# A change to a kernel

A Trainium2 kernel in raw Bass. Each change is traced through the code before it is run; then its result is given, and at the end why.

## The inputs

From the reference program:

~~~python
D_MODEL = 1024
BATCH = 1
SEQ = 512
DEPTH = 1
CHUNK = 64
Q_BLOCK = 128
FOX_HEADS = 8
FOX_HEAD_DIM = 64
FOX_WIDTH = FOX_HEADS * FOX_HEAD_DIM
GLA_HEADS = 4
GLA_KEY_DIM = 128
GLA_VAL_DIM = 256
GLA_QK_WIDTH = GLA_HEADS * GLA_KEY_DIM
GLA_V_WIDTH = GLA_HEADS * GLA_VAL_DIM
GLA_GATE_RANK = 16
GLA_GATE_TEMP = 16.0
GLA_NORM_EPS = 1e-5
PEER_HEADS = 8
PEER_N_KEYS = 128
PEER_N_EXPERTS = PEER_N_KEYS * PEER_N_KEYS
PEER_QUERY_DIM = 256
PEER_HALF = PEER_QUERY_DIM // 2
PEER_TOPK = 16
PEER_TOKEN_BLOCK = 128
ALPHA = (2.0 * DEPTH) ** 0.25
BETA = (8.0 * DEPTH) ** -0.25
LN_EPS = 1e-5
IN_SPLIT_SIZES = (FOX_WIDTH, FOX_WIDTH, FOX_WIDTH, FOX_HEADS,
                  GLA_QK_WIDTH, GLA_QK_WIDTH, GLA_V_WIDTH, GLA_V_WIDTH, GLA_GATE_RANK,
                  D_MODEL, D_MODEL)
IN_WIDTH = sum(IN_SPLIT_SIZES)
IN_SPLIT_POINTS = tuple(int(v) for v in np.cumsum(IN_SPLIT_SIZES)[:-1])
kernel_name = "hybrid_fox_gla_peer_block"
_drawn_inputs = setup_inputs
def setup_inputs(seed: int = 0) -> dict:
    key = jax.random.key(seed)
    ks = jax.random.split(key, 17)
    f32 = jnp.float32
    nrm = lambda k, shape: jax.random.normal(k, shape, f32)
    L = DEPTH
    return {
        "x": nrm(ks[0], (BATCH, SEQ, D_MODEL)),
        "w_in": nrm(ks[1], (L, D_MODEL, IN_WIDTH)) * D_MODEL ** -0.5,
        "fox_f_bias": 3.0 + 0.5 * nrm(ks[2], (L, FOX_HEADS)),
        "gla_gate_up": nrm(ks[3], (L, GLA_GATE_RANK, GLA_QK_WIDTH)) * GLA_GATE_RANK ** -0.5,
        "gla_gate_bias": 0.1 * nrm(ks[4], (L, GLA_QK_WIDTH)),
        "gla_norm_gain": 1.0 + 0.02 * nrm(ks[5], (L, GLA_HEADS, GLA_VAL_DIM)),
        "w_out_fox": nrm(ks[6], (L, FOX_WIDTH, D_MODEL)) * FOX_WIDTH ** -0.5,
        "w_out_gla": nrm(ks[7], (L, GLA_V_WIDTH, D_MODEL)) * GLA_V_WIDTH ** -0.5,
        "w_out": nrm(ks[8], (L, D_MODEL, D_MODEL)) * (D_MODEL ** -0.5 * BETA),
        "ln1_gain": 1.0 + 0.02 * nrm(ks[9], (L, D_MODEL)),
        "ln1_bias": 0.02 * nrm(ks[10], (L, D_MODEL)),
        "peer_w_query": nrm(ks[11], (L, D_MODEL, PEER_HEADS, PEER_QUERY_DIM)) * D_MODEL ** -0.5,
        "peer_sub_keys": nrm(ks[12], (L, PEER_HEADS, 2, PEER_N_KEYS, PEER_HALF)) * PEER_HALF ** -0.5,
        "peer_expert_u": nrm(ks[13], (L, PEER_N_EXPERTS, D_MODEL)) * D_MODEL ** -0.5,
        "peer_expert_v": nrm(ks[14], (L, PEER_N_EXPERTS, D_MODEL)) * BETA,
        "ln2_gain": 1.0 + 0.02 * nrm(ks[15], (L, D_MODEL)),
        "ln2_bias": 0.02 * nrm(ks[16], (L, D_MODEL)),
    }
def setup_inputs(seed=0):
    import zlib
    import numpy as np
    out = dict(_drawn_inputs(seed))
    spreads = {}
    factors = {'gla_norm_gain': 3.729, 'ln2_gain': 2.862, 'ln2_bias': 2.858}
    for name, (base, spread) in spreads.items():
        noise = np.random.default_rng([zlib.crc32(name.encode()), seed]).standard_normal(out[name].shape)
        drawn = base * np.exp(spread * noise) if base else spread * noise
        out[name] = __import__('jax').numpy.asarray(drawn.astype(out[name].dtype))
    for name, factor in factors.items():
        out[name] = (out[name] * factor).astype(out[name].dtype)
    return out
~~~

## The kernel

This version passes the check below. Parts that the changes do not touch are left out, as marked.

~~~python
from contextlib import ExitStack
import concourse.bass as bass
from concourse import mybir
ALU = mybir.AluOpType
ACT = mybir.ActivationFunctionType
AX = mybir.AxisListType
F32 = mybir.dt.float32
F32R = mybir.dt.float32r
BF16 = mybir.dt.bfloat16
U32 = mybir.dt.uint32
P = 128
D = 1024
S = 512
KC = D // P
TB = S // P
# ... lines 16 to 22 left out
PH = 8
NKEY = 128
TOPK = 16
HP = 2 * PH
# ... lines 27 to 30 left out
QW = 1024
RING = 8
STAGE = 4
UNIT = 4
NUNIT = NKEY // UNIT
KIB = 1024
NPICK = PH * TOPK
ND = S - P
GB = 32
GT = 4
NGB = ND // GB
# ... lines 42 to 85 stand in the diff
        def at(name, shape, dt, kib):
            return nc.alloc_sbuf_tensor_at(name, shape, dt, offset=origin + int(kib * KIB))
        stage = at("stage", [P, STAGE, QW], F32, 0)
        w_hi = at("w_hi", [P, RING, QW], F32R, 16)
        w_lo = at("w_lo", [P, RING, QW], F32R, 48)
        x_hi = at("x_hi", [P, KC, S], F32R, 80)
        x_lo = at("x_lo", [P, KC, S], F32R, 96)
        Q = 112
        small_sb = at("small_sb", [P, KC, SMALL], F32, Q + 0)
        glrT = at("glrT", [GRANK + 1, S], F32, Q + 1.5)
        gate_up_sb = at("gate_up_sb", [GRANK + 1, GH * GK], F32, Q + 3.5)
        xT_raw = at("xT_raw", [P, KC, S], F32, Q + 48)
        f_hi = at("f_hi", [P, 4, S], F32R, Q + 0)
        f_lo = at("f_lo", [P, 4, S], F32R, Q + 8)
        fqT = at("fqT", [P, 4, S], F32, Q + 16)
        fkT = at("fkT", [P, 4, S], F32, Q + 24)
# ... lines 102 to 115 left out
        x1 = at("x1", [P, TB, D], F32, Q + 0)
        acc0 = at("acc0", [P, D], F32, Q + 16)
# ... lines 118 to 121 left out
        score = [at(f"score{t}", [P, HP, NKEY], F32, q) for t, q in enumerate((Q + 60, Q + 20, Q + 28, Q + 36))]
        cand = at("cand", [P, PH, TOPK * TOPK], F32, Q + 68)
        pick_keys = at("pick_keys", [P, 2, ND], BF16, Q + 76)
        gate_parts = at("gate_parts", [P, 3, ND], BF16, Q + 77.5)
        gat = at("gat", [P, GATHER, D], F32, Q + 44)
# ... lines 127 to 137 left out
        E = Q + 80
# ... lines 139 to 142 left out
        iota_n = at("iota_n", [P, NKEY], F32, E + 1.5)
        tiny = at("tiny", [P, 256], F32, E + 2)
        head_sel_raw = at("head_sel_raw", [FH, FH, P], F32, Q + 8)
        head_sel = at("head_sel", [FH, FH, P], F32R, E + 3)
        cum_hi = at("cum_hi", [FH, S], F32R, Q + 6)
        cum_lo = at("cum_lo", [FH, S], F32R, Q + 14)
        gla_gain_sb = at("gla_gain_sb", [P, D], F32, E + 3)
        cum = at("cum", [FH, S], F32, E + 7)
        logf = at("logf", [FH, S], F32, E + 9)
        logf2 = at("logf2", [FH, S], F32, E + 11)
        zero_row = at("zero_row", [FH, S], F32, Q + 72)
        tmp = at("tmp", [P, 2, S], F32, E + 9)
        pT = at("pT", [P, 2, S], F32, E + 9)
        top_v = at("top_v", [P, HP, TOPK], F32, E + 3)
        top_i = at("top_i", [P, HP, TOPK], U32, E + 4)
        top_if = at("top_if", [P, HP, TOPK], F32, E + 5)
        best = at("best", [P, PH, TOPK], F32, E + 6)
        pos = at("pos", [P, PH, TOPK], U32, E + 6.5)
# ... lines 161 to 170 stand in the diff
        etot = tiny[:, 80:112].rearrange("p (h c) -> p h c", h=GH)
        negmax = tiny[:, 112:144]
        psums = tiny[:, 144:176]
        recips = tiny[:, 176:208]
        chunk_ind = tiny[:, 208:210]
        eps_col = tiny[:, 210:211]
        mv = tiny[:, 212:220].rearrange("p (t s) -> p t s", t=TB)
        sd = tiny[:, 220:224]
        f_bias = tiny[0:FH, 224:225]
        g0 = tiny[:, 64:64 + NPICK]
        gsum = tiny[:, 232:240]
        grec = tiny[:, 240:248]
        bank = [ctx.enter_context(nc.psum_tensor(f"bank{i}", [P, 512], F32)) for i in range(8)]
        fox_bank = [bank[0], bank[1], bank[2], bank[7]]
        def sem(name):
            return ctx.enter_context(nc.semaphore(name))
        landed = [sem(f"landed{i}") for i in range(STAGE)]
        hi_done, split_done, quarter_used = sem("hi_done"), sem("split_done"), sem("quarter_used")
        const_made, pool_step = sem("const_made"), sem("pool_step")
        xt_in = [sem(f"xt_in{i}") for i in range(4)]
        small_in, gate_up_in, bias_in, gla_gain_in, gain_in = sem("small_in"), sem("gate_up_in"), sem("bias_in"), sem("gla_gain_in"), sem("gain_in")
        xt_hi, xt_split = sem("xt_hi"), sem("xt_split")
        sel_ready = sem("sel_ready")
        small_done, glr_ready, ff_ready, cum_ready = sem("small_done"), sem("glr_ready"), sem("ff_ready"), sem("cum_ready")
        aux_done, proj_evac = sem("aux_done"), sem("proj_evac")
        la_ready, kdec_ready = sem("la_ready"), sem("kdec_ready")
        fox_logits, fox_max, fox_exp, fox_norm = sem("fox_logits"), sem("fox_max"), sem("fox_exp"), sem("fox_norm")
        fox_turned, fox_pT, fox_pv, fox_hi, fox_split = sem("fox_turned"), sem("fox_pT"), sem("fox_pv"), sem("fox_hi"), sem("fox_split")
        kv_done, state_done, o_read, o_evac = sem("kv_done"), sem("state_done"), sem("o_read"), sem("o_evac")
        rms_sqrt, silu_ready, o_gated = sem("rms_sqrt"), sem("silu_ready"), sem("o_gated")
        wout_done = sem("wout_done")
        oT_done, oT_hi, oT_split = sem("oT_done"), sem("oT_hi"), sem("oT_split")
        sig_ready, merged, m_hi_done, m_split = sem("sig_ready"), sem("merged"), sem("m_hi_done"), sem("m_split")
        x_in, ln_var, ln_sqrt, x1_ready, acc_ready = sem("x_in"), sem("ln_var"), sem("ln_sqrt"), sem("x1_ready"), sem("acc_ready")
        x1T_done, x1T_hi, x1T_split = sem("x1T_done"), sem("x1T_hi"), sem("x1T_split")
        q_evac, keys_in = sem("q_evac"), sem("keys_in")
        sc_done, sc_evac = sem("sc_done"), sem("sc_evac")
# ... lines 208 to 214 stand in the diff
        gates_in = [sem("gates_in_a"), sem("gates_in_b")]
        act_in = [sem("act_in_a"), sem("act_in_b")]
        gelu_done, wt_mul, wt_hi_done, wt_done = sem("gelu_done"), sem("wt_mul"), sem("wt_hi_done"), sem("wt_done")
        ffn_done = sem("ffn_done")
        ln2_in, ln2_var, ln2_sqrt, y_ready, y_out = sem("ln2_in"), sem("ln2_var"), sem("ln2_sqrt"), sem("y_ready"), sem("y_out")
        act_step, dve_step = sem("act_step"), sem("dve_step")
        n_proj = 9 * 4
        first_merge = n_proj
        first_wout = first_merge + 4 * KC
# ... lines 224 to 231 stand in the diff
        def wait_product(eng, name, r):
            if name in AUX:
                eng.wait_ge(aux_done, 4 * AUX.index(name) + r + 1)
# ... lines 235 to 246 stand in the diff
            load_x(0)
            load_x(1)
            m = 0
            for n in range(first_expert):
# ... lines 251 to 258 left out
            for k in range(NKEY):
                load(first_expert + k, expert_uT[k])
            for k in range(NKEY):
                load(first_value + k, expert_v[k])
            for t in range(TB):
                sp.wait_ge(y_ready, t + 1)
                sp.dma_start(out[t * P:(t + 1) * P, :], acc0[:] if t == 0 else x1[:, t, :]).then_inc(y_out, 16)
            sp.wait_ge(y_out, 16 * TB)
        @block.gpsimd
        def _(pool):
            steps = [0]
            def step(ins):
                steps[0] += 1
                ins.then_inc(pool_step, 1)
                pool.wait_ge(pool_step, steps[0])
# ... lines 274 to 281 left out
            step(nc.gpsimd.affine_select(out=ident[:], in_=ident[:], compare_op=ALU.not_equal, fill=1.0, base=0,
                                         pattern=[[-1, P]], channel_multiplier=1))
            step(nc.gpsimd.affine_select(out=ident_b[:], in_=ident_b[:], compare_op=ALU.not_equal, fill=1.0, base=0,
                                         pattern=[[-1, P]], channel_multiplier=1))
            step(nc.gpsimd.affine_select(out=mask_b[:], in_=mask_b[:], compare_op=ALU.is_ge, fill=NEG, base=0,
                                         pattern=[[-1, P]], channel_multiplier=1))
            step(nc.gpsimd.affine_select(out=later[:], in_=later[:], compare_op=ALU.is_ge, fill=0.0, base=-1,
                                         pattern=[[-1, P]], channel_multiplier=1))
            step(nc.gpsimd.memset(later[CHUNK:P, 0:CHUNK], 0.0))
            step(nc.gpsimd.memset(chunk_ind[0:CHUNK, 0:1], 1.0))
# ... lines 292 to 324 stand in the diff
            def mm3(dst, l_hi, l_lo, r_hi, r_lo, first, last):
                mm(dst, l_lo, r_hi, start=first, stop=False)
                mm(dst, l_hi, r_lo, start=False, stop=False)
                return mm(dst, l_hi, r_hi, start=False, stop=last)
            quarter = [0]
            def columns(dst, a_hi, a_lo, kc=KC):
                n = quarter[0]
                pe.wait_ge(split_done, n + 1)
                s = n % RING
                for k in range(kc):
                    c = slice(k * P, (k + 1) * P)
                    ins = mm3(dst, w_hi[:, s, c], w_lo[:, s, c], a_hi[:, k, :], a_lo[:, k, :], k == 0, k == kc - 1)
                quarter[0] += 1
                return ins.then_inc(quarter_used, 1)
            def rows(dsts, a_hi, a_lo):
                for q in range(4):
                    n = quarter[0]
                    pe.wait_ge(split_done, n + 1)
# ... lines 343 to 477 left out
            for t in range(TB):
                r = slice(t * P, (t + 1) * P)
                for half in range(2):
                    for k in range(KC):
                        n = first_wout + 4 * half + k // 2
                        if t == 0:
                            pe.wait_ge(split_done, n + 1)
# ... lines 485 to 497 left out
            for c in range(HP):
                if c >= 4:
                    pe.wait_ge(q_evac, c - 3)
                columns(bank[4 + c % 4][:], x_hi, x_lo)
            pe.wait_ge(q_evac, HP)
            pe.wait_ge(keys_in, 16)
            def key_scores(t):
                for g in range(4):
# ... lines 506 to 508 left out
                        hp = 4 * g + j
                        ins = mm(bank[4 + g][:, j * P:(j + 1) * P], qT[:, t, hp, :], keys[:, hp, :],
                                 start=True, stop=True)
                    ins.then_inc(sc_done, 1)
# ... lines 513 to 524 stand in the diff
                pe.wait_ge(picks_ready, t)
                if t >= 2:
                    pe.wait_ge(picks_evac, t - 1)
# ... lines 528 to 544 left out
            for tile in range(NKEY):
                if tile in TURN_AT:
                    turn_picks(TURN_AT[tile])
                score_tile(tile)
                for g in range(groups_by(tile - 1), groups_by(tile)):
                    gate_group(g)
            def value_part(v, b, half):
                n = first_value + v
                s, w = n % RING, v % WT
                r, c = slice((b - 1) * P, b * P), slice(half * 512, half * 512 + 512)
                return mm3(bank[2 * b + half][:], wt_hi[:, w, r], wt_lo[:, w, r], w_hi[:, s, c], w_lo[:, s, c],
                           v == 0, v == NKEY - 1)
# ... lines 557 to 569 stand in the diff
                    for v in range(NKEY - TAIL_TILES, NKEY):
                        ins = value_part(v, b, half)
                    ins.then_inc(ffn_done, 1)
        @block.scalar
        def _(sc):
            act_f = nc.scalar.activation
            steps = [0]
            def step(ins):
                steps[0] += 1
                ins.then_inc(act_step, 1)
                sc.wait_ge(act_step, steps[0])
            next_hi = [0]
            def round_quarter(n, slot, width, land, free):
                sc.wait_ge(landed[slot % STAGE], land)
                if free is not None:
                    sc.wait_ge(quarter_used, free)
                act_f(w_hi[:, slot, 0:width], stage[:, slot % STAGE, 0:width], ACT.Copy).then_inc(hi_done, 1)
# ... lines 587 to 596 left out
            for k in range(KC):
# ... lines 598 to 601 left out
                act_f(x_hi[:, k, :], xT_raw[:, k, :], ACT.Copy).then_inc(xt_hi, 1)
# ... lines 603 to 655 left out
            for i in range(NS + 5):
                if i < NS:
# ... lines 658 to 661 left out
                    act_f(probs[:, i % 4, 0:w], fox_bank[i % 4][:, 0:w], ACT.Exp, bias=negmax[:, i:i + 1],
                          accum_out=psums[:, i:i + 1]).then_inc(fox_exp, 1)
# ... lines 664 to 675 left out
            for t in range(TB):
# ... lines 677 to 679 left out
                for half in range(2):
                    b = bank[4 + 2 * (t % 2) + half]
                    act_f(o[:, t, half * 512:half * 512 + 512], b[:], ACT.Copy)
                    for j in range(2):
                        ins = act_f(tmp[:, half, j * GV:(j + 1) * GV], b[:, j * GV:(j + 1) * GV], ACT.Square,
                                    accum_out=ss[:, 4 * t + 2 * half + j:4 * t + 2 * half + j + 1])
# ... lines 686 to 715 left out
            sc.dma_start(x1[:], x.rearrange("(t p) d -> p t d", p=P)).then_inc(x_in, 16)
            ahead(first_wout + 7)
            round_merged(KC - 1)
            sc.dma_start(keys[:], keysT).then_inc(keys_in, 16)
            sc.wait_ge(m_split, KC)
            sc.dma_start(ln_g1[:], ln1_gain.broadcast_to([P, D])).then_inc(gain_in, 16)
            sc.dma_start(ln_b1[:], ln1_bias.broadcast_to([P, D])).then_inc(gain_in, 16)
# ... lines 723 to 734 left out
            for c in range(HP):
# ... lines 736 to 738 left out
                if c == 0:
                    act_f(acc0[:], x1[:, 0, :], ACT.Copy, scale=ALPHA).then_inc(acc_ready, 1)
            for t in range(TB):
                for g in range(4):
                    sc.wait_ge(sc_done, 4 * t + g + 1)
                    act_f(score[t][:, 4 * g:4 * g + 4, :],
# ... lines 745 to 748 left out
            def evac_picks(t):
                r = slice((t - 1) * P, t * P)
                sc.wait_ge(picks_turned, t)
                act_f(pick_keys[:, :, r], bank[2][:, 0:2 * P].rearrange("p (a t) -> p a t", a=2), ACT.Copy)
                act_f(gate_parts[:, 0, r], bank[2][:, 2 * P:3 * P], ACT.Copy).then_inc(picks_evac, 1)
            def gelu_tile(t):
# ... lines 755 to 764 stand in the diff
                if j == 0 and b >= 2:
                    sc.wait_ge(gm_written[b % 2], 16 * (b // 2))
                act_f(gstage[b % 2][:, :, GT * j:GT * j + GT],
                      bank[4 + g % 4][:].rearrange("p (t i) -> p i t", t=GT), ACT.Copy).then_inc(gm_evac, 1)
                if j == GB // GT - 1:
                    sc.wait_ge(gm_evac, g + 1)
                    sc.dma_start(gate_dram[:, :, b, :].rearrange("u p c -> p u c"),
                                 gstage[b % 2][:, :, :].rearrange("p (u c) t -> p u (c t)", c=UNIT)).then_inc(gm_written[b % 2], 16)
            def load_unit(u):
                for parity in range(2):
# ... lines 775 to 782 stand in the diff
                    sc.wait_ge(quarter_used, first_value + v - WT + 1)
                act_f(wt_hi[:, v % WT, :], act[:, v // UNIT % 2, v % UNIT, :], ACT.Copy).then_inc(wt_hi_done, 1)
            last_group_tile = FIRST_GATE + GATE_SPAN - 1
            for t in range(NKEY):
                if t in EXP_AT:
                    exp_gates(EXP_AT[t])
                if t in TURN_AT:
                    evac_picks(TURN_AT[t])
                gelu_tile(t)
                ahead(first_expert + t + 4)
                store_tile(t)
                for g in range(groups_by(t - 1), groups_by(t)):
# ... lines 795 to 800 left out
                if t == NKEY - 2:
# ... lines 802 to 805 left out
            for v in range(1, NKEY):
                round_weight(v)
                if v + 3 < NKEY:
                    ahead(first_value + v + 3)
# ... lines 810 to 820 stand in the diff
                    normalize(0)
            for t in range(1, TB):
                normalize(t)
        @block.vector
        def _(dve):
            v = nc.vector
            steps = [0]
            def step(ins):
                steps[0] += 1
                ins.then_inc(dve_step, 1)
                dve.wait_ge(dve_step, steps[0])
            for k in range(KC):
                dve.wait_ge(xt_hi, k + 1)
                v.tensor_tensor(x_lo[:, k, :], xT_raw[:, k, :], x_hi[:, k, :], ALU.subtract).then_inc(xt_split, 1)
            step(v.memset(zero_row[:], 0.0))
            dve.wait_ge(ff_ready, 1)
            step(v.scalar_tensor_tensor(out=logf[:], in0=logf[:], scalar=0.0, in1=logf2[:], op0=ALU.min, op1=ALU.subtract))
            step(v.tensor_tensor_scan(cum[:], logf[:], zero_row[:], 0.0, ALU.add, ALU.add))
            step(v.tensor_copy(cum_hi[:], cum[:]))
            v.tensor_tensor(cum_lo[:], cum[:], cum_hi[:], ALU.subtract).then_inc(cum_ready, 1)
            for r in range(TB):
                dve.wait_ge(proj_evac, 8 + r + 1)
                v.scalar_tensor_tensor(out=la[:, r, :], in0=la[:, r, :], scalar=0.0, in1=tmp[:, r % 2, :],
                                       op0=ALU.min, op1=ALU.subtract).then_inc(la_ready, 1)
            for r in range(TB):
                dve.wait_ge(proj_evac, 20 + r + 1)
                v.tensor_tensor(kdec[:, r, :], kdec[:, r, :], tmp[:, r % 2, :], ALU.mult).then_inc(kdec_ready, 1)
            NS = FH * TB
            for i in range(NS + 5):
# ... lines 850 to 853 left out
                if 1 <= i < NS + 1:
# ... lines 855 to 858 left out
                    v.tensor_scalar(probs[:, s % 4, 0:w], probs[:, s % 4, 0:w], recips[:, s:s + 1], None,
                                    ALU.mult).then_inc(fox_norm, 1)
                if i >= 5 and (i - 5) % 8 == 7:
                    c = (i - 5) // 8
                    dve.wait_ge(fox_hi, c + 1)
                    v.tensor_tensor(f_lo[:, c, :], bank[5 + c % 2][:], f_hi[:, c, :], ALU.subtract).then_inc(fox_split, 1)
            for c in range(NCH):
                for h in range(GH):
# ... lines 867 to 871 left out
                    else:
                        dve.wait_ge(state_done, 4 * (c - 1) + h + 1)
                        v.scalar_tensor_tensor(out=state[:, c % 2, h, :], in0=state[:, 1 - c % 2, h, :],
                                               scalar=etot[:, h, c:c + 1], in1=bank[h][:, 0:GV],
                                               op0=ALU.mult, op1=ALU.add).then_inc(state_done, 1)
# ... lines 877 to 885 left out
            for r in range(8):
# ... lines 887 to 889 left out
                v.tensor_tensor(o[:, t, c], o[:, t, c], tmp[:, r % 2, :], ALU.mult).then_inc(o_gated, 1)
            for k in range(KC):
                dve.wait_ge(oT_hi, k + 1)
                v.tensor_tensor(o_lo[:, k, :], bank[k][:], o_hi[:, k, :], ALU.subtract).then_inc(oT_split, 1)
            def split_merged(d):
                dve.wait_ge(m_hi_done, d + 1)
                v.tensor_tensor(m_lo_parts[d // 4][:, d % 4, :], sig_b[:, d % 2, :], m_hi[:, d, :],
                                ALU.subtract).then_inc(m_split, 1)
            for d in range(KC):
# ... lines 899 to 903 left out
                v.tensor_tensor(sig_b[:, d % 2, :], sig_a[:, d % 2, :], sig_b[:, d % 2, :], ALU.add).then_inc(merged, 1)
# ... lines 905 to 912 left out
            def norm_apply(src, t, gain, bias, var, sqrt, done):
# ... lines 914 to 918 left out
                v.scalar_tensor_tensor(out=src, in0=src, scalar=sd[:, t:t + 1], in1=bias[:],
                                       op0=ALU.mult, op1=ALU.add).then_inc(done, 1)
            def split_x1(t):
                for half in range(2):
                    dve.wait_ge(x1T_hi, 2 * t + half + 1)
                    k = slice(4 * half, 4 * half + 4)
                    v.tensor_tensor(x_lo[:, k, t * P:(t + 1) * P], bank[2 * t + half][:].rearrange("p (k t) -> p k t", k=4),
                                    x_hi[:, k, t * P:(t + 1) * P], ALU.subtract).then_inc(x1T_split, 1)
            dve.wait_ge(x_in, 16)
            dve.wait_ge(gain_in, 32)
            for t in range(TB):
                for half in range(2):
# ... lines 931 to 934 left out
                    c = slice(half * 512, half * 512 + 512)
                    ins = v.scalar_tensor_tensor(out=x1[:, t, c], in0=x1[:, t, c], scalar=ALPHA, in1=bank[2 * t + half][:],
                                                 op0=ALU.mult, op1=ALU.add)
                step(ins)
                norm_stats(x1[:, t, :], t).then_inc(ln_var, 1)
                norm_apply(x1[:, t, :], t, ln_g1, ln_b1, ln_var, ln_sqrt, x1_ready)
                if t >= 1:
                    split_x1(t - 1)
# ... lines 943 to 999 stand in the diff
                ti = top_if[:].rearrange("p (h s) k -> p h s k", s=2)
                eq = cand[:].rearrange("p h (k o) -> p h k o", o=TOPK)
# ... lines 1002 to 1014 stand in the diff
                gx = ijg[:, t % 2, 2, :].rearrange("p (h k) -> p h k", h=PH)
                step(v.tensor_reduce(gsum, gx, AX.X, ALU.add))
                step(v.reciprocal(grec, gsum))
                share = grec.unsqueeze(2).broadcast_to(heads)
                if t == 0:
                    step(v.tensor_tensor(g0.rearrange("p (h k) -> p h k", h=PH), gx, share, ALU.mult))
                else:
                    v.tensor_tensor(gx, gx, share, ALU.mult).then_inc(picks_ready, 1)
            def split_gates(t):
                r = slice((t - 1) * P, t * P)
                dve.wait_ge(picks_evac, t)
# ... lines 1026 to 1054 stand in the diff
            keys_of = iota_g[:].unsqueeze(1).broadcast_to(pairs)
            def by_pair(values):
                return values.rearrange("p (b t) -> p b t", t=2).unsqueeze(2).broadcast_to(pairs)
            def one_hots(g):
                tok = slice(GT * g, GT * g + GT)
# ... lines 1060 to 1064 left out
                for part in range(3):
                    ins = v.tensor_tensor(oh_gate[:, g % 2, part], oh_i[:, g % 2],
                                          by_pair(gate_parts[:, part, tok]), ALU.mult)
                ins.then_inc(oh_ready, 1)
            for g in range(NGROUP):
# ... lines 1070 to 1077 stand in the diff
                    dve.wait_ge(gates_in[u % 2], 16 * (u // 2 + 1))
                    dve.wait_ge(act_in[u % 2], 16 * (u // 2 + 1))
                a = act[:, u % 2, k, :].rearrange("p (b t) -> p b t", b=NGB)
                v.tensor_tensor(a, a, gates[:, u % 2, :, k, :], ALU.mult).then_inc(wt_mul, 1)
            def weight_low(w):
# ... lines 1083 to 1105 stand in the diff
                    norm_apply(acc0[:], 0, ln_g2, ln_b2, ln2_var, ln2_sqrt, y_ready)
            for t in range(1, TB):
                for half in range(2):
                    c = slice(half * 512, half * 512 + 512)
                    dve.wait_ge(ffn_done, 2 * (t - 1) + half + 1)
                    ins = v.scalar_tensor_tensor(out=x1[:, t, c], in0=x1[:, t, c], scalar=ALPHA, in1=bank[2 * t + half][:],
                                                 op0=ALU.mult, op1=ALU.add)
                step(ins)
                norm_stats(x1[:, t, :], t).then_inc(ln2_var, 1)
                norm_apply(x1[:, t, :], t, ln_g2, ln_b2, ln2_var, ln2_sqrt, y_ready)
def kernel(**inputs):
# ... lines 1117 to 1119 left out
    def of(name):
        return np.ascontiguousarray(inputs[name])[0]
    x = of("x")
    w_in = of("w_in")
    widths = [512, 512, 512, FH, GH * GK, GH * GK, D, D, GRANK, D, D]
    at = [sum(widths[:i]) for i in range(len(widths))]
# ... lines 1126 to 1129 left out
    def rows(w, half, q):
# ... lines 1131 to 1135 left out
    w_gla, w_fox, w_out = of("w_out_gla"), of("w_out_fox"), of("w_out")
    for d in range(D // P):
        quarters += [columns(mga, d), columns(mgb, d), columns(w_gla, d)]
    quarters += [rows(w_out, half, q) for half in range(2) for q in range(4)]
    w_query = of("peer_w_query").reshape(D, HP * P)
    quarters += [columns(w_query, c) for c in range(HP)]
    arrays = {
        "xT": x.reshape(S, KC, P).transpose(2, 1, 0),
        "x": x.reshape(S, D),
        "mix_stream": np.stack(quarters),
        "fox_stream": np.stack([columns(w_fox, d) for d in range(D // P)]),
        "small_w": np.concatenate([ff, ff, ff, ff, glr], axis=1).reshape(KC, P, SMALL).transpose(1, 0, 2),
        "fox_f_bias": of("fox_f_bias")[None],
        "gate_up": of("gla_gate_up"),
        "gate_bias": of("gla_gate_bias")[None],
        "gla_gain": of("gla_norm_gain").reshape(1, D),
        "ln1_gain": of("ln1_gain")[None], "ln1_bias": of("ln1_bias")[None],
# ... lines 1153 to 1159 stand in the diff
    nc = bacc.Bacc("TRN2", target_bir_lowering=False, num_devices=1)
    args = {k: nc.dram_tensor(f"in_{k}", a.shape, mybir.dt.from_np(a.dtype), kind="ExternalInput").ap()
            for k, a in arrays.items()}
    out = nc.dram_tensor("out_0", (S, D), F32, kind="ExternalOutput").ap()
    build(nc, out=out, **args)
    r = run_bass_kernel_spmd(nc, [{f"in_{k}": a for k, a in arrays.items()}], core_ids=[0])
    return r.results[0]["out_0"].reshape(1, S, D)
~~~

## The check

Each version is built for the chip and then run in the instruction-level simulator with its race detector on. The run must end, and the outputs must be finite and agree with the reference within bounds. A version can fail by a data race, a semaphore race, a deadlock, NaN or inf, wrong values, a read of memory that it has not written, or a refusal by the build. The simulator fills memory that was never written with NaN and refuses most reads of bytes that still belong to an earlier tile.

## Change 1, to the kernel above

~~~diff
--- before.py
+++ after.py
@@ -42,44 +42,25 @@
 NGROUP = ND // GT
 WT = 5
 GATHER = 4
-TOPK0_END = 12.5
-TOPK_SPAN = 19.6
-TOPK_TICKS = 16
-EXP_AT = {14: 0, 31: 1, 50: 2, 68: 3}
-TURN_AT = {43: 1, 62: 2, 74: 3}
-FIRST_GATE = 75
-GATE_SPAN = 46
-TAIL_TICKS = NPICK - 3 * TOPK_TICKS - 2 * NGROUP // 3
-FIRST_VTICK = 5
-LAST_VTICK = 117
-LN_LOAD = 118
+EXP_AT = {9: 0, 20: 1, 32: 2, 44: 3}
+TURN_AT = {27: 1, 39: 2, 50: 3}
+FIRST_GATE = 50
+GATE_SPAN = 48
+CHUNK_PICKS = 16
+FIRST_PICK = 10
+LAST_PICK = 116
 LN_FIRST = 121
 TAIL_TILES = 4
 def groups_by(tile):
     return max(0, min(NGROUP, (tile - FIRST_GATE + 1) * NGROUP // GATE_SPAN))
-def gate_ticks(g):
-    return 2 * (g + 1) // 3
-def vticks_by(v):
-    if v < FIRST_VTICK:
-        return 0
-    return min(NPICK, (v - FIRST_VTICK + 1) * NPICK // (LAST_VTICK - FIRST_VTICK + 1))
-def gathers_by_tile():
-    when = []
-    for t in (1, 2, 3):
-        for i in range(TOPK_TICKS):
-            when.append(int(TOPK0_END + TOPK_SPAN * (t - 1) + (i + 0.5) * TOPK_SPAN / TOPK_TICKS))
-    for tile in range(NKEY):
-        for g in range(groups_by(tile - 1), groups_by(tile)):
-            when += [tile] * (gate_ticks(g) - gate_ticks(g - 1) if g else gate_ticks(0))
-    for i in range(TAIL_TICKS):
-        when.append(FIRST_GATE + GATE_SPAN + i * 6 // TAIL_TICKS)
-    for v in range(NKEY):
-        when += [NKEY + v] * (vticks_by(v) - vticks_by(v - 1))
-    return when
+def picks_by(v):
+    return max(0, min(NPICK, (v - FIRST_PICK + 1) * NPICK // (LAST_PICK - FIRST_PICK + 1)))
+def on_vector(tile):
+    return tile >= NKEY and (tile - NKEY) % 2 == 1
 def build(nc, xT, x, mix_stream, fox_stream, small_w, fox_f_bias, gate_up, gate_bias, gla_gain,
-          ln1_gain, ln1_bias, ln2_gain, ln2_bias, keysT, expert_uT, expert_u, expert_v, out):
+          ln1_gain, ln1_bias, ln2_gain, ln2_bias, keysT, expert_uT, expert_v, out):
     gate_dram = nc.dram_tensor("gate_scratch", [NUNIT, P, NGB, UNIT * GB], F32, kind="Internal").ap()
-    act_dram = nc.dram_tensor("activation_scratch", [NUNIT, P, UNIT, ND], F32, kind="Internal").ap()
+    act_dram = nc.dram_tensor("activation_scratch", [NKEY, P, S], F32, kind="Internal").ap()
     with ExitStack() as ctx:
         origin = (nc.sbuf_base + 127) // 128 * 128
         ctx.enter_context(nc.sbuf_tensor("arena", [P, (411 * KIB // 2 + 128) // 4], F32))
@@ -161,10 +142,12 @@
         pos_i = at("pos_i", [P, 2, PH, TOPK], U32, E + 4)
         pos_f = at("pos_f", [P, 2, PH, TOPK], F32, E + 3)
         ijg = at("ijg", [P, 2, 3, P], F32, E + 7)
-        spare = at("spare", [P, P], F32, E + 10)
+        aidx = at("aidx", [P, NPICK], U32, E + 10)
+        spare = at("spare", [P, P], F32, E + 10.5)
+        token = at("token", [P, 1], F32, E + 11)
         eidx = at("eidx", [P, NPICK], U32, E + 0.5)
-        s_dot = at("s_dot", [P, NPICK], F32, E + 1)
-        act_out = [at("act_out_a", [P, ND], F32, E + 10.5), at("act_out_b", [P, ND], F32, E + 12)]
+        weight = at("weight", [P, NPICK], F32, E + 1)
+        act_out = [at("act_out_a", [P, S], F32, Q + 56), at("act_out_b", [P, S], F32, Q + 58)]
         stats = tiny[:, 0:48]
         ss = tiny[:, 48:64]
         rs = tiny[:, 64:80]
@@ -208,7 +191,8 @@
         best_ready, gate_exp, picks_ready, picks_turned = sem("best_ready"), sem("gate_exp"), sem("picks_ready"), sem("picks_turned")
         picks_evac, parts_ready, eidx_ready = sem("picks_evac"), sem("parts_ready"), sem("eidx_ready")
         gathered = [sem(f"gathered{i}") for i in range(GATHER)]
-        picked, s_gelu = sem("picked"), sem("s_gelu")
+        act_got = [sem("act_got_a"), sem("act_got_b")]
+        picked, value_split = sem("picked"), sem("value_split")
         oh_made, oh_ready, gm_done, gm_evac = sem("oh_made"), sem("oh_ready"), sem("gm_done"), sem("gm_evac")
         gm_written = [sem("gm_written_a"), sem("gm_written_b")]
         act_written = [sem("act_written_a"), sem("act_written_b")]
@@ -224,8 +208,6 @@
         first_query = first_wout + 8
         first_expert = first_query + HP
         first_value = first_expert + NKEY
-        gather_tile = gathers_by_tile()
-        assert len(gather_tile) == 2 * NPICK and gather_tile == sorted(gather_tile)
         PT_UNITS = ["fq", "fk", "z", "fv", "gk", "sfx", "gq", "tot", "gv0", "gv1"]
         AUX = ["z", "sfx", "tot"]
         STREAMED = [name for name in PT_UNITS if name not in AUX] + ["gg0", "gg1"]
@@ -235,12 +217,18 @@
             else:
                 by_column = name in ("fq", "fk", "gq")
                 eng.wait_ge(quarter_used, 4 * STREAMED.index(name) + (r + 1 if by_column else 4))
+        def wait_split(eng, n):
+            tile = n - first_expert
+            if on_vector(tile):
+                eng.wait_ge(value_split, sum(on_vector(k) for k in range(tile + 1)))
+            else:
+                eng.wait_ge(split_done, n + 1 - sum(on_vector(k) for k in range(tile + 1)))
         block = ctx.enter_context(nc.Block())
         @block.sync
         def _(sp):
             def load(n, src, width=QW):
                 if n >= STAGE:
-                    sp.wait_ge(split_done, n - STAGE + 1)
+                    wait_split(sp, n - STAGE)
                 sp.dma_start(stage[:, n % STAGE, 0:width], src).then_inc(landed[n % STAGE], 16)
             def load_x(j):
                 sp.dma_start(xT_raw[:, 2 * j:2 * j + 2, :], xT[:, 2 * j:2 * j + 2, :]).then_inc(xt_in[j], 16)
@@ -292,33 +280,47 @@
             step(nc.gpsimd.memset(chunk_ind[CHUNK:P, 1:2], 1.0))
             step(nc.gpsimd.affine_select(out=head_sel_raw[:], in_=head_sel_raw[:], compare_op=ALU.not_equal, fill=-1.0, base=0,
                                          pattern=[[-1, FH], [0, P]], channel_multiplier=1))
+            step(nc.gpsimd.iota(token[:], pattern=[[0, 1]], base=0, channel_multiplier=1,
+                                allow_small_or_imprecise_dtypes=True))
             nc.gpsimd.iota(iota_n[:], pattern=[[1, NKEY]], base=0, channel_multiplier=0,
                            allow_small_or_imprecise_dtypes=True).then_inc(const_made, 1)
             def split_low(n, slot, width):
                 pool.wait_ge(hi_done, n + 1)
                 nc.gpsimd.tensor_tensor(w_lo[:, slot, 0:width], stage[:, slot % STAGE, 0:width],
                                         w_hi[:, slot, 0:width], ALU.subtract).then_inc(split_done, 1)
-            gathers = [0]
-            def gather(table):
-                g = gathers[0]
-                if g == 0:
-                    pool.wait_ge(sc_done, 4 * TB)
-                    pool.wait_ge(eidx_ready, 1)
-                if g >= GATHER:
-                    pool.wait_ge(picked, g - GATHER + 1)
-                k = g % NPICK
-                nc.gpsimd.indirect_dma_start(out=gat[:, g % GATHER, :], out_offset=None, in_=table,
-                                             in_offset=bass.IndirectOffsetOnAxis(ap=eidx[:, k:k + 1], axis=0)
-                                             ).then_inc(gathered[g % GATHER], 16)
-                gathers[0] += 1
             for n in range(first_expert):
                 fox = first_merge <= n < first_wout and (n - first_merge) % 4 == 3
                 split_low(n, n % RING, 512 if fox else QW)
-            values = expert_v.rearrange("e p c -> (e p) c")
+            acts = act_dram.rearrange("i j (t o) -> (i j t) o", o=1)
+            rows = expert_v.rearrange("e p c -> (e p) c")
+            def gather_act(k):
+                nc.gpsimd.indirect_dma_start(out=weight[:, k:k + 1], out_offset=None, in_=acts,
+                                             in_offset=bass.IndirectOffsetOnAxis(ap=aidx[:, k:k + 1], axis=0)
+                                             ).then_inc(act_got[k // CHUNK_PICKS % 2], 16)
+            def gather_row(k):
+                if k >= GATHER:
+                    pool.wait_ge(picked, k - GATHER + 1)
+                nc.gpsimd.indirect_dma_start(out=gat[:, k % GATHER, :], out_offset=None, in_=rows,
+                                             in_offset=bass.IndirectOffsetOnAxis(ap=eidx[:, k:k + 1], axis=0)
+                                             ).then_inc(gathered[k % GATHER], 16)
+            acts_due, rows_due = 0, 0
             for tile in range(2 * NKEY):
-                split_low(first_expert + tile, (first_expert + tile) % RING, QW)
-                while gathers[0] < 2 * NPICK and gather_tile[gathers[0]] + 4 <= tile:
-                    gather(expert_u if gathers[0] < NPICK else values)
+                n, v = first_expert + tile, tile - NKEY
+                if not on_vector(tile):
+                    split_low(n, n % RING, QW)
+                if v == FIRST_PICK - 6:
+                    pool.wait_ge(eidx_ready, 1)
+                    for parity in range(2):
+                        pool.wait_ge(act_written[parity], 16 * NKEY // 2)
+                while acts_due < min(NPICK, 4 * (v - FIRST_PICK + 7), picks_by(v - 4) + 2 * CHUNK_PICKS):
+                    gather_act(acts_due)
+                    acts_due += 1
+                while rows_due < picks_by(v - 4):
+                    gather_row(rows_due)
+                    rows_due += 1
+            while rows_due < NPICK:
+                gather_row(rows_due)
+                rows_due += 1
         @block.tensor
         def _(pe):
             mm, tr = nc.tensor.matmul, nc.tensor.transpose
@@ -513,12 +515,12 @@
             def score_tile(tile):
                 n = first_expert + tile
                 s = n % RING
-                pe.wait_ge(split_done, n + 1)
+                wait_split(pe, n)
                 if tile >= 2:
                     pe.wait_ge(gelu_done, tile - 1)
                 for c in range(KC):
                     w = slice(c * P, (c + 1) * P)
-                    ins = mm3(bank[tile % 2][:, 0:ND], w_hi[:, s, w], w_lo[:, s, w], x_hi[:, c, P:S], x_lo[:, c, P:S],
+                    ins = mm3(bank[tile % 2][:], w_hi[:, s, w], w_lo[:, s, w], x_hi[:, c, :], x_lo[:, c, :],
                               c == 0, c == KC - 1)
                 ins.then_inc(quarter_used, 1)
             def turn_picks(t):
@@ -557,13 +559,14 @@
             pe.wait_ge(gm_evac, NGROUP)
             pe.wait_ge(parts_ready, TB - 1)
             for v in range(NKEY - TAIL_TILES):
-                pe.wait_ge(split_done, first_value + v + 1)
+                wait_split(pe, first_value + v)
                 pe.wait_ge(wt_done, v + 1)
                 for b in range(1, TB):
                     for half in range(2):
                         ins = value_part(v, b, half)
                 ins.then_inc(quarter_used, 1)
-            pe.wait_ge(split_done, first_value + NKEY)
+            wait_split(pe, first_value + NKEY - 2)
+            wait_split(pe, first_value + NKEY - 1)
             pe.wait_ge(wt_done, NKEY)
             for b in range(1, TB):
                 for half in range(2):
@@ -755,10 +758,10 @@
                 sc.wait_ge(quarter_used, first_expert + t + 1)
                 if t >= 2:
                     sc.wait_ge(act_written[t % 2], 16 * (t // 2))
-                act_f(act_out[t % 2][:], bank[t % 2][:, 0:ND], ACT.Gelu).then_inc(gelu_done, 1)
+                act_f(act_out[t % 2][:], bank[t % 2][:], ACT.Gelu).then_inc(gelu_done, 1)
             def store_tile(t):
                 sc.wait_ge(gelu_done, t + 1)
-                sc.dma_start(act_dram[t // UNIT, :, t % UNIT, :], act_out[t % 2][:]).then_inc(act_written[t % 2], 16)
+                sc.dma_start(act_dram[t], act_out[t % 2][:]).then_inc(act_written[t % 2], 16)
             def evac_group(g):
                 b, j = divmod(g, GB // GT)
                 sc.wait_ge(gm_done, g + 1)
@@ -775,8 +778,8 @@
                     sc.wait_ge(act_written[parity], 16 * (2 * u + 2))
                 sc.dma_start(gates[:, u % 2].rearrange("p b c t -> p (b c t)"),
                              gate_dram[u].rearrange("p b c -> p (b c)")).then_inc(gates_in[u % 2], 16)
-                sc.dma_start(act[:, u % 2].rearrange("p c t -> p (c t)"),
-                             act_dram[u].rearrange("p c t -> p (c t)")).then_inc(act_in[u % 2], 16)
+                sc.dma_start(act[:, u % 2], act_dram[UNIT * u:UNIT * u + UNIT, :, P:S].rearrange("c p t -> p c t")
+                             ).then_inc(act_in[u % 2], 16)
             def round_weight(v):
                 sc.wait_ge(wt_mul, v + 1)
                 if v >= WT:
@@ -810,11 +813,8 @@
                 if v % UNIT == 0 and v // UNIT + 1 < NUNIT:
                     sc.wait_ge(wt_done, v)
                     load_unit(v // UNIT + 1)
-                if v == 2:
+                if v == LN_FIRST - 2:
                     sc.wait_ge(picked, NPICK)
-                    act_f(s_dot[:], s_dot[:], ACT.Gelu).then_inc(s_gelu, 1)
-                if v == LN_LOAD + 1:
-                    sc.wait_ge(picked, 2 * NPICK)
                     sc.dma_start(ln_g2[:], ln2_gain.broadcast_to([P, D])).then_inc(ln2_in, 16)
                     sc.dma_start(ln_b2[:], ln2_bias.broadcast_to([P, D])).then_inc(ln2_in, 16)
                 if v == LN_FIRST + 1:
@@ -943,57 +943,47 @@
             split_x1(TB - 1)
             square = [P, PH, TOPK, TOPK]
             heads = [P, PH, TOPK]
-            ticks = [0]
-            def score_pick():
-                g = ticks[0]
-                row = gat[:, g % GATHER, :]
-                dve.wait_ge(gathered[g % GATHER], 16 * (g // GATHER + 1))
-                v.tensor_tensor_reduce(row, row, x1[:, 0, :], 1.0, 0.0, ALU.mult, ALU.add,
-                                       accum_out=s_dot[:, g:g + 1]).then_inc(picked, 1)
-                ticks[0] += 1
-            def add_pick():
-                g = ticks[0]
-                k = g - NPICK
-                dve.wait_ge(gathered[g % GATHER], 16 * (g // GATHER + 1))
-                dve.wait_ge(picked, g)
-                v.scalar_tensor_tensor(out=acc0[:], in0=gat[:, g % GATHER, :], scalar=s_dot[:, k:k + 1], in1=acc0[:],
+            def add_pick(k):
+                dve.wait_ge(gathered[k % GATHER], 16 * (k // GATHER + 1))
+                if k >= 1:
+                    dve.wait_ge(picked, k)
+                v.scalar_tensor_tensor(out=acc0[:], in0=gat[:, k % GATHER, :], scalar=weight[:, k:k + 1], in1=acc0[:],
                                        op0=ALU.mult, op1=ALU.add).then_inc(picked, 1)
-                ticks[0] += 1
-            def top16(vals, idx, src, rows_n, tick):
+            def weigh_picks(c):
+                r = slice(c * CHUNK_PICKS, (c + 1) * CHUNK_PICKS)
+                dve.wait_ge(act_got[c % 2], 16 * CHUNK_PICKS * (c // 2 + 1))
+                step(v.tensor_tensor(weight[:, r], weight[:, r], g0[:, r], ALU.mult))
+            def top16(vals, idx, src, rows_n):
                 for a in range(rows_n):
                     ins = v.max(vals[:, a, 0:8], src[:, a, :])
                 step(ins)
                 for a in range(rows_n):
                     ins = v.max_index(idx[:, a, 0:8], vals[:, a, 0:8], src[:, a, :])
-                tick()
                 step(ins)
                 for a in range(rows_n):
                     ins = v.match_replace(src[:, a, :], vals[:, a, 0:8], src[:, a, :], NEG_REPLACE)
-                tick()
                 step(ins)
                 for a in range(rows_n):
                     ins = v.max(vals[:, a, 8:16], src[:, a, :])
-                tick()
                 step(ins)
                 for a in range(rows_n):
                     ins = v.max_index(idx[:, a, 8:16], vals[:, a, 8:16], src[:, a, :])
-                tick()
                 return ins
-            def first_level(t, tick):
+            def first_level(t):
                 dve.wait_ge(sc_evac, 4 * t + 4)
-                step(top16(top_v, top_i, score[t], HP, tick))
+                step(top16(top_v, top_i, score[t], HP))
                 v.tensor_copy(top_if[:], top_i[:])
                 tv = top_v[:].rearrange("p (h s) k -> p h s k", s=2)
                 step(v.tensor_tensor(
                     cand[:].rearrange("p h (a b) -> p h a b", a=TOPK),
                     tv[:, :, 0, :].unsqueeze(3).broadcast_to(square), tv[:, :, 1, :].unsqueeze(2).broadcast_to(square), ALU.add))
-            def second_level(t, tick):
-                step(top16(best, pos, cand, PH, tick))
+            def second_level(t):
+                step(top16(best, pos, cand, PH))
                 if t >= 3:
                     dve.wait_ge(picks_turned, t - 2)
                 v.tensor_tensor(ijg[:, t % 2, 2, :].rearrange("p (h k) -> p h k", h=PH), best[:],
                                 best[:, :, 0:1].broadcast_to(heads), ALU.subtract).then_inc(best_ready, 1)
-            def decode(t, tick):
+            def decode(t):
                 v.tensor_scalar(pos_i[:, 0, :, :], pos[:], 4, None, ALU.logical_shift_right)
                 step(v.tensor_scalar(pos_i[:, 1, :, :], pos[:], TOPK - 1, None, ALU.bitwise_and))
                 step(v.tensor_copy(pos_f[:], pos_i[:]))
@@ -1002,13 +992,10 @@
                 for a in range(2):
                     ins = v.tensor_tensor(eq, pos_f[:, a, :, :].unsqueeze(3).broadcast_to(square),
                                           iota_n[:, 0:TOPK].unsqueeze(1).unsqueeze(1).broadcast_to(square), ALU.is_equal)
-                    tick()
                     step(ins)
                     ins = v.tensor_tensor(eq, eq, ti[:, :, a, :].unsqueeze(2).broadcast_to(square), ALU.mult)
-                    tick()
                     step(ins)
                     ins = v.tensor_reduce(ijg[:, t % 2, a, :].rearrange("p (h k) -> p h k", h=PH), eq, AX.X, ALU.add)
-                    tick()
                     step(ins)
             def finish_gates(t):
                 dve.wait_ge(gate_exp, t + 1)
@@ -1026,29 +1013,22 @@
                 step(v.tensor_tensor(spare[:], bank[2][:, 2 * P:3 * P], gate_parts[:, 0, r], ALU.subtract))
                 step(v.tensor_copy(gate_parts[:, 1, r], spare[:]))
                 v.tensor_tensor(gate_parts[:, 2, r], spare[:], gate_parts[:, 1, r], ALU.subtract).then_inc(parts_ready, 1)
-            def no_pick():
-                pass
-            due = [0]
-            def pick_in_turn():
-                due[0] += TOPK_TICKS
-                if due[0] >= 14:
-                    due[0] -= 14
-                    score_pick()
-            first_level(0, no_pick)
-            second_level(0, no_pick)
-            decode(0, no_pick)
+            first_level(0)
+            second_level(0)
+            decode(0)
             step(v.scalar_tensor_tensor(out=spare[:], in0=ijg[:, 0, 0, :], scalar=float(NKEY), in1=ijg[:, 0, 1, :],
                                         op0=ALU.mult, op1=ALU.add))
-            v.tensor_copy(eidx[:], spare[:]).then_inc(eidx_ready, 1)
+            v.tensor_copy(eidx[:], spare[:])
+            step(v.tensor_scalar(spare[:], spare[:], float(S), None, ALU.mult))
+            step(v.tensor_scalar(spare[:], spare[:], token[:], None, ALU.add))
+            v.tensor_copy(aidx[:], spare[:]).then_inc(eidx_ready, 1)
             for t in range(1, TB):
-                first_level(t, pick_in_turn)
+                first_level(t)
                 finish_gates(t - 1)
-                second_level(t, pick_in_turn)
+                second_level(t)
                 if t >= 2:
                     split_gates(t - 1)
-                decode(t, pick_in_turn)
-                while ticks[0] < TOPK_TICKS * t:
-                    score_pick()
+                decode(t)
             finish_gates(TB - 1)
             step(v.tensor_copy(iota_g[:], iota_n[:].unsqueeze(2).broadcast_to([P, NKEY, 2])))
             pairs = [P, GT // 2, NKEY, 2]
@@ -1070,8 +1050,6 @@
                 if g == 8:
                     split_gates(TB - 1)
                 one_hots(g)
-                while ticks[0] < TOPK_TICKS * (TB - 1) + gate_ticks(g):
-                    score_pick()
             def weigh(w):
                 u, k = divmod(w, UNIT)
                 if k == 0:
@@ -1083,23 +1061,27 @@
                 dve.wait_ge(wt_hi_done, w + 1)
                 v.tensor_tensor(wt_lo[:, w % WT, :], act[:, w // UNIT % 2, w % UNIT, :], wt_hi[:, w % WT, :],
                                 ALU.subtract).then_inc(wt_done, 1)
-            while ticks[0] < NPICK - 4:
-                score_pick()
+            def split_value(tile):
+                n = first_expert + tile
+                dve.wait_ge(hi_done, n + 1)
+                v.tensor_tensor(w_lo[:, n % RING, :], stage[:, n % STAGE, :], w_hi[:, n % RING, :],
+                                ALU.subtract).then_inc(value_split, 1)
+            split_value(NKEY + 1)
             weigh(0)
-            while ticks[0] < NPICK:
-                score_pick()
             for w in range(NKEY):
                 if w + 1 < NKEY:
                     weigh(w + 1)
                 weight_low(w)
-                if w == FIRST_VTICK - 1:
-                    dve.wait_ge(s_gelu, 1)
+                if w + 3 < NKEY and on_vector(NKEY + w + 3):
+                    split_value(NKEY + w + 3)
+                if w == FIRST_PICK:
                     dve.wait_ge(acc_ready, 1)
-                    step(v.tensor_tensor(s_dot[:], s_dot[:], g0, ALU.mult))
-                while ticks[0] < NPICK + vticks_by(w):
-                    add_pick()
+                for k in range(picks_by(w - 1), picks_by(w)):
+                    if k % CHUNK_PICKS == 0:
+                        weigh_picks(k // CHUNK_PICKS)
+                    add_pick(k)
                 if w == LN_FIRST:
-                    dve.wait_ge(picked, 2 * NPICK)
+                    dve.wait_ge(picked, NPICK)
                     norm_stats(acc0[:], 0).then_inc(ln2_var, 1)
                 if w == LN_FIRST + 2:
                     dve.wait_ge(ln2_in, 32)
@@ -1153,7 +1135,6 @@
         "ln2_gain": of("ln2_gain")[None], "ln2_bias": of("ln2_bias")[None],
         "keysT": of("peer_sub_keys").reshape(HP, NKEY, P).transpose(2, 0, 1),
         "expert_uT": of("peer_expert_u").reshape(NKEY, NKEY, KC, P).transpose(0, 3, 2, 1).reshape(NKEY, P, D),
-        "expert_u": of("peer_expert_u"),
         "expert_v": of("peer_expert_v").reshape(NKEY, NKEY, D),
     }
     arrays = {k: np.ascontiguousarray(a) for k, a in arrays.items()}
~~~

### Trace

1. Hunks in order.
   - Schedule constants are replaced. `picks_by` and `on_vector` are new, `gather_tile` and `expert_u` go, and `act_dram` becomes `[NKEY, P, S]`.
   - Arena: `aidx` at E+10, `spare` at E+10.5, `token` at E+11, `weight` at E+1, `act_out` at Q+56 and Q+58.
   - Semaphores: `act_got` (two) and `value_split` come in, `s_gelu` goes.
   - `wait_split` is added and the load wait uses it.
   - GpSimd: an iota into `token`, odd value splits skipped, gathers into `weight` and `gat`.
   - TensorE: score tiles take all 512 columns, and split waits change.
   - ScalarE: gelu over 512 columns, store per tile, a strided `act` load, and the LN load at v=119.
   - VectorE: `add_pick`, `weigh_picks`, `split_value`, an address computation, and no ticks.

2. Can the two-engine split lose a count? The vector tiles are 129, 131, ..., 255. `split_value(NKEY + 1)` comes before the loop, w=0 splits 131, w=2 splits 133, and w=124 splits 255. That makes 64 increments, in order. For tile 130 the GpSimd count wanted is n+1-1, and GpSimd has skipped just one. For negative tiles the sum is 0. TensorE's tail waits for 126 (GpSimd, covering 124) and 127 (VectorE, covering 125). The counts agree.

3. Are `w_lo` and `stage` still protected when VectorE splits? `dve.wait_ge(hi_done, n + 1)` follows ScalarE's rounding, which waited on `quarter_used` for the ring slot. The load of n waits for the split of n-4 from whichever engine made it. Both reuses are ordered.

4. Is there a cycle among VectorE, GpSimd and ScalarE? VectorE at w needs rows up to `picks_by(w)`, issued by GpSimd at v=w+4. For even v, GpSimd needs the hi part of value w+4, which ScalarE rounds at v=w+1 if `ahead` is inclusive (its body is left out). `round_weight(w+1)` needs `wt_mul` w+2, given by `weigh(w+1)` at the start of trip w. `quarter_used` there concerns value w-4, and its `wt_done` is already given. At w=10 the chain closes with value 14, and at w=116 with value 120. GpSimd's `picked` wait trails by four rows and needs only earlier VectorE trips. No cycle appears.

5. PSUM and score width: `bank[tile % 2][:]` is 512 fp32, 2 KiB, exactly one bank. The right operand is `x_hi[:, c, :]`, 512 columns. `gelu_done` at tile-1 protects reuse. Legal.

6. `act_out` at Q+56..60 lies on `gat[:, 3, :]`, since `gat` covers Q+44..60. Rows start at v=14, as `picks_by(10)`=1. Before that, at v=4, GpSimd waits on both parities for 16*64 = 1024, which is all 128 stores. So the gather cannot land on a pending store. At the other end, ScalarE has waited on `sc_done` up to 16 before gelu 0, so key-score readers are finished. Omitted allocations in this region cannot be checked further.

7. The `act` load takes `act_dram[4u:4u+4, :, P:S]` as c p t to p c t: 4 by 384 per partition, equal to the destination. `load_unit` starts with the shown parity waits 16*(2u+2), enough for tiles 4u..4u+3. Tokens 128..511 match `ND`.

8. Address arithmetic: `eidx` = 128i+j, then times 512, plus the token. The largest is 16383*512+127 = 8388223, below 2^24, so fp32 holds it exactly. `acts` flattens i, j, t in that order. The copy of `spare` into `eidx` precedes the in-place multiply in the queue, and each later read of `spare` follows a `step`. The formula is sound if `token` holds the partition number.

9. Does `token` hold it then? The only writer under that name is `nc.gpsimd.iota(token[:], ...)` in the opening constants, at byte E+11 KiB. `tmp = at("tmp", [P, 2, S], F32, E + 9)` is 2*512*4 = 4096 bytes, E+9..E+13, so `tmp[:, 1, 0]` is exactly `token`. `pT` has the same extent, and `logf2` starts at E+11 on partitions 0..7.

   `tmp` is filled after the constants. VectorE reads `tmp[:, r % 2, :]` for la, r=0..3, where r=1 and 3 use half 1. It reads it again for `kdec`, and eight times for `o_gated`, all long before `decode(0)`. The ScalarE squares also write `tmp[:, half, ...]` with half=1. No second iota restores the bytes. Other long-lived constants, `iota_n` at E+1.5 and `tiny` at E+2..3, sit outside this range, but `token` does not.

10. Effect: the last `tmp` contents are the gating factors multiplied into `o` (a small real number, given `silu_ready`), unrelated to p. `aidx` becomes expert*512 plus that value, converted to an integer. Partition 100 should read token 100 of its expert but reads a token near the start. The address stays inside the scratch tensor for such small values, so the fetched gelu is finite and belongs to another token. `weigh_picks` multiplies it by `g0`, and `add_pick` builds block 0 of the output from it. All 128 picks of nearly every token in block 0 carry wrong coefficients. ln2 does not remove that.

11. Could the iota into `token` race with the first writer of E+11? ScalarE's waits on `const_made` are in left-out lines, so this stays undecided.

12. `act_got` counting: chunk 0 is awaited at w=10 with 256 on `act_got[0]`. Column 32 (chunk 2, the same semaphore) is issued at v=14, because `picks_by(10)+32` = 33. GpSimd gets there through the hi part of value 14, which rests on ScalarE v=11 and on `wt_mul` 12. `weigh(11)` gives that count before `weigh_picks(0)` in the same trip. Nothing shown orders gather 32 after the wait of 256. The Trainium skill's DMA page warns that two transfers in flight on one semaphore can satisfy a count early. By time, columns 0..15 were issued at v=4..7 and will usually have landed, yet the order is missing. A strict detector may report this.

13. LN: the last pick is at w=116. ScalarE waits for `picked` 128 at v=119, then loads `ln_g2`. VectorE takes statistics at w=121. No cycle.

14. Weighing: the overwritten `token` is certain on every schedule and gives finite, wrong coefficients for token block 0. The shared `act_got` count is a real weakness that could be reported first as a semaphore race. The undecided iota ordering ranks lower. The forecast is wrong values, with the semaphore race as the main alternative.

Verdict before the run: it gives wrong values (chance of passing: 4 in 100).

### Result

The version read memory that it had not written, or went out of bounds.

~~~text
RuntimeError: Attempt to read data for sbuf tensor token_130 (id: 88) accessed memory that's potentially conflicting with
  - tmp_118 (line 68, 
~~~

## Trying a fix

Step 9 found the reported fault: the read of `token_130` meets bytes that `tmp_118` has taken over, since `tmp` spans E+9 to E+13 and `token` stood at E+11; the message is cut after that. A slot in `tiny` that no printed slice names keeps the partition numbers. Step 12's `act_got` weakness is mended too: each chunk gets its own semaphore.

~~~diff
--- before.py
+++ after.py
@@ -145,5 +145,5 @@
         aidx = at("aidx", [P, NPICK], U32, E + 10)
         spare = at("spare", [P, P], F32, E + 10.5)
-        token = at("token", [P, 1], F32, E + 11)
+        token = tiny[:, 248:249]
         eidx = at("eidx", [P, NPICK], U32, E + 0.5)
         weight = at("weight", [P, NPICK], F32, E + 1)
@@ -192,5 +192,5 @@
         picks_evac, parts_ready, eidx_ready = sem("picks_evac"), sem("parts_ready"), sem("eidx_ready")
         gathered = [sem(f"gathered{i}") for i in range(GATHER)]
-        act_got = [sem("act_got_a"), sem("act_got_b")]
+        act_got = [sem(f"act_got{i}") for i in range(NPICK // CHUNK_PICKS)]
         picked, value_split = sem("picked"), sem("value_split")
         oh_made, oh_ready, gm_done, gm_evac = sem("oh_made"), sem("oh_ready"), sem("gm_done"), sem("gm_evac")
@@ -281,5 +281,5 @@
             step(nc.gpsimd.affine_select(out=head_sel_raw[:], in_=head_sel_raw[:], compare_op=ALU.not_equal, fill=-1.0, base=0,
                                          pattern=[[-1, FH], [0, P]], channel_multiplier=1))
-            step(nc.gpsimd.iota(token[:], pattern=[[0, 1]], base=0, channel_multiplier=1,
+            step(nc.gpsimd.iota(token, pattern=[[0, 1]], base=0, channel_multiplier=1,
                                 allow_small_or_imprecise_dtypes=True))
             nc.gpsimd.iota(iota_n[:], pattern=[[1, NKEY]], base=0, channel_multiplier=0,
@@ -297,5 +297,5 @@
                 nc.gpsimd.indirect_dma_start(out=weight[:, k:k + 1], out_offset=None, in_=acts,
                                              in_offset=bass.IndirectOffsetOnAxis(ap=aidx[:, k:k + 1], axis=0)
-                                             ).then_inc(act_got[k // CHUNK_PICKS % 2], 16)
+                                             ).then_inc(act_got[k // CHUNK_PICKS], 16)
             def gather_row(k):
                 if k >= GATHER:
@@ -952,5 +952,5 @@
             def weigh_picks(c):
                 r = slice(c * CHUNK_PICKS, (c + 1) * CHUNK_PICKS)
-                dve.wait_ge(act_got[c % 2], 16 * CHUNK_PICKS * (c // 2 + 1))
+                dve.wait_ge(act_got[c], 16 * CHUNK_PICKS)
                 step(v.tensor_tensor(weight[:, r], weight[:, r], g0[:, r], ALU.mult))
             def top16(vals, idx, src, rows_n):
@@ -1021,5 +1021,5 @@
             v.tensor_copy(eidx[:], spare[:])
             step(v.tensor_scalar(spare[:], spare[:], float(S), None, ALU.mult))
-            step(v.tensor_scalar(spare[:], spare[:], token[:], None, ALU.add))
+            step(v.tensor_scalar(spare[:], spare[:], token, None, ALU.add))
             v.tensor_copy(aidx[:], spare[:]).then_inc(eidx_ready, 1)
             for t in range(1, TB):
~~~

Column 248 of `tiny` lies past `grec`, which ends at 248, and inside its 256 columns, so the iota survives until `aidx` is made. Each of the eight `act_got` semaphores receives exactly 256, all counted by its wait. Six more semaphores are needed, which likely fits. The remaining risk is a fault behind the first, in the new gathers, the reuse of `gat` bytes by `act_out`, or a left-out line; it seems moderate. Chance of passing: 77 in 100.

The patched version passed the check.

The run confirms that the patched version passes the simulator's check; it was not run on a chip. The patch cures the fault and gives up no part of the change; it costs six more semaphores. The two mends were run together, so neither is proven alone: the failing run never judged the `act_got` counts. Another mend for `token`, which was not run, is to run its iota again. GpSimd would first wait for the last use of `tmp`, and VectorE would wait for that iota before it reads `token[:]`. It also needs that no tile in the left-out lines takes those bytes in between.

## Why change 1 failed

The deciding rule is in the check's statement: it refuses most reads of bytes that still belong to an earlier tile. The instruction that reads is `step(v.tensor_scalar(spare[:], spare[:], token[:], None, ALU.add))`: `token` is new in the diff, and this is its only reader there. Before the change nothing printed in E+9 to E+13 had to outlive `tmp`: `spare` and `act_out` stood there but were written later, and `iota_n` and `tiny` lay below.

A chip would be harmed too (not run). The code puts other data in `token`, so `aidx` would pick another address and block 0 would get wrong coefficients.

The trace in hindsight. Step 9 found the overwritten bytes. The misstep is step 10, repeated in 14: "finite, wrong coefficients". It followed the data as a chip would and skipped the check's own rule, printed above the trace, that most such reads are refused. The run therefore stops at the read of `token[:]`, before any value can be compared, so the forecast should have been a refused read of memory, not wrong values.

Step 12's second weakness survives a recount. Column 32 is issued at v=14, since `picks_by(10)` is 1, on the same semaphore that `weigh_picks(0)` awaits for 256. Its increment is not counted by that wait, and it is ordered neither after the wait nor after the 16 gathers that the wait counts. The patched version lacks the weakness: `act_got[k // CHUNK_PICKS]` gives each chunk its own semaphore, and its wait counts all 16 × 16 = 256. The failing run did not reach a verdict on it.

To carry over. When a constant made at the start gets a fixed offset in a hand-laid arena, compare its bytes with every buffer that is written between the constant's own write and its last read. If they meet and the buffer is a tensor of its own, as `tmp` is here, expect this checker to refuse the next read of the constant rather than report wrong values.
